# A change to a kernel

A Trainium2 kernel in raw Bass. Each change is traced through the code before it is run; then its result is given, and at the end why.

## The inputs

From the reference program:

~~~python
D_MODEL = 1024
BATCH = 1
SEQ = 256
DEPTH = 2
N_A_LAYERS = DEPTH // 2
N_B_LAYERS = DEPTH - N_A_LAYERS
PLE_DIM = 256
SSM_DIM = D_MODEL
SSM_GROUP_DIM = 16
SSM_GROUPS = SSM_DIM // SSM_GROUP_DIM
SSM_STATE = 64
SSM_CHUNK = 128
N_HEADS = 8
HEAD_DIM = 64
Q_BLOCK = 128
REL_BUCKETS = 32
REL_MAX_EXACT = REL_BUCKETS // 2
REL_MAX_DIST = 128
D_FF = 2816
CONV_WIDTH = 3
NEG_INF = -1e30
EPS = 1e-6
A_HEADS = 8
A_KV_HEADS = 2
A_WIDTH = A_HEADS * HEAD_DIM
A_KV_WIDTH = A_KV_HEADS * HEAD_DIM
IDX_HEADS = 4
IDX_DIM = 64
IDX_SCALE = (IDX_HEADS * IDX_DIM) ** -0.5
TOPK_MAX = 256
POOL_WINDOWS = (2, 4, 8, 16)
POOL_GROUP = 128
POOL_WIDTH = POOL_GROUP * len(POOL_WINDOWS)
EVEN_MIX_WIDTH = A_WIDTH + POOL_WIDTH
EVEN_IN_COLS = A_WIDTH + 2 * A_KV_WIDTH + IDX_HEADS * IDX_DIM + IDX_DIM + IDX_HEADS + POOL_WIDTH
C_HEADS = 16
C_WIDTH = C_HEADS * HEAD_DIM
D_FF_2 = -(-8 * D_MODEL // (3 * 256)) * 256
N_EVEN = (DEPTH + 1) // 2
N_ODD = DEPTH // 2
def setup_inputs(seed=0):
    out = dict(first_inputs(seed))
    for name, value in second_inputs(seed + 1).items():
        if name != "x":
            out[name + "_2"] = value
    return out
def setup_inputs(seed=0):
    import zlib
    import numpy as np
    out = dict(_drawn_inputs(seed))
    spreads = {}
    factors = {'ssm_norm': 3.835,
     'ssm_lambda_re': 8.0,
     'lambda_q1': 3.418,
     'lambda_k1': 4.62,
     'lambda_q2': 2.94,
     'lambda_k2': 4.326,
     'ple_norm': 3.691,
     'ev_q_norm_g_2': 8.0,
     'ev_k_norm_g_2': 8.0}
    for name, (base, spread) in spreads.items():
        noise = np.random.default_rng([zlib.crc32(name.encode()), seed]).standard_normal(out[name].shape)
        drawn = base * np.exp(spread * noise) if base else spread * noise
        out[name] = __import__('jax').numpy.asarray(drawn.astype(out[name].dtype))
    for name, factor in factors.items():
        out[name] = (out[name] * factor).astype(out[name].dtype)
    return out
~~~

## The kernel

This version passes the check below. Parts that the changes do not touch are left out, as marked.

~~~python
import math
from contextlib import ExitStack
import numpy as np
import concourse.bass as bass
from concourse import mybir
P = 128
D = 1024
T = 256
KT = D // P
TT = T // P
FF = 2816
STEPS = FF // (2 * P)
GROUPS, GDIM, STATE = 64, 16, 64
PAIRS = GROUPS // 2
HEADS, HD = 8, 64
SEL = 64
# ... lines 17 to 20 left out
ROUND = 1.5 * 2.0 ** 23
# ... lines 22 to 47 left out
MIX = 15264
class Count:
    def __init__(self, sem):
        self.sem, self.n, self.i, self.per = sem, 0, None, 0
# ... lines 52 to 58 left out
class Counts:
# ... lines 60 to 65 left out
    def up(self, ins, name):
        c = self.of(name)
        c.n += 1
        ins.then_inc(c.sem, 1)
    def up_and_wait(self, ins, name):
        self.up(ins, name)
        self.eng.wait_ge(self.of(name).sem, self.of(name).value())
    def tell(self, name):
        c = self.of(name)
        c.n += 1
        self.eng.sem_inc(c.sem, 1)
    def wait(self, name, k=1):
        c = self.of(name)
        c.n += k
        self.eng.wait_ge(c.sem, c.value())
# ... lines 81 to 87 left out
def program(nc, a, out):
# ... lines 89 to 91 left out
    with ctx:
        def sb(name, shape, dt=f32):
            return ctx.enter_context(nc.sbuf_tensor(name, shape, dt))
# ... lines 95 to 98 left out
        sq = sb("sq", [P, KT, T])
        par = sb("par", [P, N_COLS])
# ... lines 101 to 106 stand in the diff
        with nc.sbuf_tensor("s5_area", [P, 2, 2 * KT, T], f32) as s5_area:
            pass
        opnd = [sb(f"opnd{i}", [P, 2, KT, T], f32r) for i in range(2)] + [opnd_first]
        acc = ctx.enter_context(nc.psum_tensor("acc", [P, 4, 512], f32))
        up = [ctx.enter_context(nc.psum_tensor(f"up{i}", [P, 2, T], f32)) for i in range(2)]
        aux = [ctx.enter_context(nc.psum_tensor(f"aux{i}", [P, 512], f32)) for i in range(2)]
        eps, neg_lam, sub_g, lam_e = little[:, 0:1], little[:, 1:2], little[:, 2:3], little[:, 3:5]
        def pcol(name, lo=0, n=None):
# ... lines 115 to 120 left out
        def sem(name):
            if name not in sems:
                sems[name] = ctx.enter_context(nc.semaphore(name))
            return sems[name]
# ... lines 125 to 127 left out
        dma = {n: sem(f"dma_{n}") for n in DMAS}
        def carve(*sizes):
            at, views = 0, []
# ... lines 131 to 141 left out
        (s_cs, s_sn, s_p, s_c, s_b, s_y, s_tmat, s_prep, s_mag, s_phi, s_e, s_t, s_init) = carve(
            (PAIRS, P), (PAIRS, P), (2, 2, 2 * T), (2, PAIRS, 32), (2, KT, P), (2, T), (P,), (3, PAIRS), (PAIRS,),
            (PAIRS,), (3, PAIRS), (2, 2, 2), (2, 2))
        s_p = s_p.rearrange("p a e (k t) -> p a e k t", k=2)
        s_work = s_y.rearrange("p a (b c) -> p (a b) c", c=PAIRS)
        s_m = s5_area[:, 0].rearrange("p k t -> p (k t)").rearrange(
            "p (m e k t) -> p m e k t", m=4, e=2, k=2)
        s_raw = s5_area[:, 1].rearrange("p k t -> p (k t)").rearrange(
            "p (a b c) -> p a b c", a=4, b=PAIRS)
        (f_u, f_c, f_gg, f_h, f_pe) = carve((4, 258), (4, T), (2, T), (2, T), (4, T))
# ... lines 152 to 163 stand in the diff
        b_hi, b_lo = (v[:, START["w_in"] + 2].rearrange("p (r m c) -> p r m c", r=2, m=KT) for v in (w_hi, w_lo))
        def by_chunk(v):
            return v.rearrange("p e k (c t) -> p e (k c) t", c=2)
        def chunks(v):
            return v.rearrange("p e (c t) -> p e c t", c=2)
        def local(table, n, k):
            return table[:, 2 * n:2 * n + 2].unsqueeze(2).broadcast_to([P, 2, k, P])
        def hi(name):
            return opnd[SET[name]][:, 0]
        def lo(name):
            return opnd[SET[name]][:, 1]
        block = ctx.enter_context(nc.Block())
        @block.sync
        def _(sp):
# ... lines 178 to 197 left out
        def _(pool):
            c = Counts(pool, sem)
            def low_part(s, k=0):
                c.wait("w_hi_ready")
# ... lines 202 to 207 stand in the diff
                low_part(s)
            def sums(n):
                m, r = s_m[:, n % 3], s_m[:, 3]
# ... lines 211 to 213 left out
            def products(n):
                z = s_m[:, n % 3]
                c.wait("s5_scan")
                if n:
# ... lines 218 to 223 stand in the diff
                if n == KT:
# ... lines 225 to 239 left out
            c.wait("pool_in", 2)
            src, dst = e_u, e_pb
            for g in range(4):
                wdt = 2 ** g
                c.up_and_wait(nc.gpsimd.tensor_tensor(dst[:, g:, 16:], src[:, g:, 16:], src[:, g:, 16 - wdt:16 + T - wdt],
                                                      ALU.add), "pool_step")
                src, dst = dst, e_pa if g % 2 == 0 else e_pb
            pool.wait_ge(dma["causal"], 48)
# ... lines 248 to 250 left out
            pool.wait_ge(sem("pool_step"), c.of("pool_step").value())
# ... lines 252 to 254 left out
        def _(act):
# ... lines 256 to 258 left out
            def high_part(s, i=None):
                dyn = 0 if i is None else i
                act.wait_ge(ring_full[s % RING], dyn * 16 + 16 * (s // RING + 1))
                if s >= SPLIT:
                    act.wait_ge(sem("mm_done"), dyn * RING + (s - SPLIT + 1))
                c.up(A(w_hi[:, s % SPLIT], ring[:, s % RING], ACT.Copy), "w_hi_ready")
            def high_parts_to(s):
                while ahead[0] <= min(s, N_SLOTS - 1):
                    high_part(ahead[0])
                    ahead[0] += 1
# ... lines 269 to 273 left out
            def from_psum(name, m, src, buf, scale=1.0):
# ... lines 275 to 277 left out
                c.up_and_wait(A(b, src, ACT.Copy, scale=scale), "act_step")
                c.up(A(hi(name)[:, m], b, ACT.Copy), "hi_ready")
            def rms(tokens=False):
                nc.scalar.preload_act_table_set("natural_log_exp_and_others")
                c.wait("ssq")
                c.up_and_wait(A(rstd[:], aux[1][:, 0:T], ACT.Ln, scale=1.0 / D, bias=eps), "act_step")
                c.up(A(rstd[:], rstd[:], ACT.Exp, scale=-0.5), "rstd")
                if tokens:
                    c.up_and_wait(A(tok[:, 2:4], aux[0][:, 0:2], ACT.Ln, scale=1.0 / D, bias=eps), "act_step")
                    c.up(A(tok[:, 2:4], tok[:, 2:4], ACT.Exp, scale=-0.5), "rstd_tok")
            act.dma_start(s_prep, a["s5_par"]).then_inc(dma["s5_par"], 16)
            act.dma_start(s_tmat, a["tmat"]).then_inc(dma["s5_t"], 16)
# ... lines 290 to 302 left out
            act.dma_start(s_b, a["s5_b"]).then_inc(dma["s5_mat"], 16)
# ... lines 304 to 306 left out
            c.wait("s5_turn")
            c.up(A(w[:, 4], s_phi, ACT.Sin, scale=TWO_PI), "s5_sc")
            c.up(A(w[:, 5], s_phi, ACT.Sin, scale=TWO_PI / 2), "s5_sc")
            c.up(A(s_e[:, 2], w[:, 12], ACT.Sin, scale=TWO_PI), "s5_sc")
# ... lines 311 to 317 stand in the diff
            s5_tables(0)
            c.wait("eps")
            rms()
# ... lines 321 to 324 left out
            act.wait_ge(sem("mm_done"), 3)
            c.up(A(b_hi, s_b, ACT.Copy), "b_hi")
            c.wait("s5_c_ready")
            for m in range(KT):
                act.wait_ge(sem("up_free"), m // 2 + 1)
# ... lines 330 to 336 stand in the diff
                c.up_and_wait(A(s_y[:, 1], s_y[:, 0], ACT.Gelu_apprx_tanh), "act_step")
                c.up(A(hi("s5")[:, m], s_y[:, 1], ACT.Copy), "hi_ready")
# ... lines 339 to 342 left out
            for m in range(KT):
                s = START["glu"] + m
                high_parts_to(s + 2)
                act.wait_ge(sem("mm_done"), s + 1)
# ... lines 347 to 396 left out
            def residual(name, S):
# ... lines 398 to 413 stand in the diff
                c.wait("neg_max")
# ... lines 415 to 419 left out
            def attn_copy(n, at, per):
                nk = n % 2 + 1
                c.wait("at_ps")
                src = up[n % 2][:].rearrange("p a t -> p (a t)").rearrange("p (j k q) -> p j k q", j=per, k=4 // per)
# ... lines 424 to 435 left out
            act.dma_start(d_half, a["halves"]).then_inc(dma["halves"], 16)
# ... lines 437 to 449 stand in the diff
                    attn_copy(n - 3, d_at, 1)
                if n % 2 and 5 <= n < 2 * HEADS + 5:
                    h = (n - 5) // 2
# ... lines 453 to 466 stand in the diff
            ffn(1, "ple1")
            ple(1, ["even"])
# ... lines 469 to 471 left out
            act.dma_start(e_causal, a["causal"]).then_inc(dma["causal"], 16)
            act.dma_start(e_cnt, a["count"]).then_inc(dma["causal"], 16)
# ... lines 474 to 482 stand in the diff
                    softmax_exp(n, e_l, e_st)
# ... lines 484 to 504 left out
            for n in range(STICKS + 5):
                if n < STICKS:
                    c.wait("z_sb")
                    t = k_t[:, n % 2]
                    c.up_and_wait(A(t, k_z[:, n % 4], ACT.Abs), "act_step")
                    c.up_and_wait(A(t, t, ACT.Exp, scale=-1.0), "act_step")
# ... lines 511 to 524 left out
        def _(dve):
            c = Counts(dve, sem)
            V = nc.vector
            def step(ins):
                c.up_and_wait(ins, "dve_step")
            def low_tile(name, m, squares=True):
                c.wait("hi_ready")
# ... lines 532 to 535 left out
            def low_of(name, m, buf):
                c.wait("hi_ready")
                c.up(V.tensor_tensor(lo(name)[:, m], buf[:, m % 2], hi(name)[:, m].bitcast(f32), ALU.subtract),
                     "lo_ready")
            def add_square(m):
                c.wait("sq_ready")
                if m > 1:
                    dve.wait_ge(sem("sq_sum"), c.of("sq_sum").value())
                if m:
                    c.up(V.tensor_tensor(sq[:, 0], sq[:, 0], sq[:, m], ALU.add), "sq_sum")
            def over_rms(dst, u):
                c.up_and_wait(V.tensor_tensor(dst, up[u][:], rstd[:].unsqueeze(1).broadcast_to([P, 2, T]), ALU.mult),
                              "up_free")
# ... lines 549 to 556 left out
            c.up_and_wait(V.tensor_tensor(w[:, 1], lr, w[:, 0], ALU.mult), "s5_mu")
# ... lines 558 to 566 left out
            def s5_turns(g):
                q = slice(8 * g, 8 * g + 8)
                step(V.tensor_tensor(s_cs[:, q], s_tmat.unsqueeze(1).broadcast_to([P, 8, P]),
                                     s_phi[:, q].unsqueeze(2).broadcast_to([P, 8, P]), ALU.mult))
                less_whole_turns(s_sn[:, q], s_cs[:, q], s_sn[:, q])
                c.tell("s5_frac")
            def s5_cosines(g):
                q = slice(8 * g, 8 * g + 8)
# ... lines 575 to 580 stand in the diff
            for m in range(KT):
# ... lines 582 to 598 stand in the diff
                    step(V.tensor_scalar(w[:, 6], w[:, 6], -2.0, 1.0, ALU.mult, ALU.add))
                    step(V.tensor_tensor(w[:, 6], w[:, 6], s_mag, ALU.mult))
                    step(V.tensor_scalar(w[:, 6], w[:, 6], -1.0, None, ALU.add))
# ... lines 602 to 612 left out
                    step(V.tensor_tensor(w[:, 10], w[:, 10], w[:, 11], ALU.subtract))
                    step(V.tensor_tensor(w[:, 10], w[:, 10], w[:, 8], ALU.mult))
# ... lines 615 to 620 stand in the diff
                    fi = w[:, 10].unsqueeze(2).broadcast_to([P, PAIRS, 32])
                    step(V.tensor_tensor(t0, cr, fr, ALU.mult))
                    step(V.tensor_tensor(t1, ci, fi, ALU.mult))
                    step(V.tensor_tensor(s_c[:, 0], t0, t1, ALU.subtract))
                    step(V.tensor_tensor(t0, cr, fi, ALU.mult))
                    step(V.tensor_tensor(t1, ci, fr, ALU.mult))
# ... lines 627 to 645 stand in the diff
            def s5_scans(n):
                z = s_m[:, n % 3]
# ... lines 648 to 665 left out
            def s5_back(n):
                if n:
                    c.wait("s5_y")
                for e in range(2):
# ... lines 670 to 677 stand in the diff
                                                     ALU.mult, ALU.add), "s5_ysum")
            def s5_low(m):
                c.wait("hi_ready")
                c.up(V.tensor_tensor(lo("s5")[:, m], s_y[:, 1], hi("s5")[:, m].bitcast(f32), ALU.subtract), "lo_ready")
# ... lines 682 to 696 left out
            for m in range(KT):
# ... lines 698 to 700 left out
                c.up_and_wait(V.tensor_tensor(x[:, m], x[:, m], f_h[:, 0], ALU.add), "x_ready")
# ... lines 702 to 704 left out
            def ffn(l, end):
# ... lines 706 to 710 left out
                c.wait("rstd")
                def tile(s, k, u, i, n, parity, part):
                    dve.wait_ge(sem("mm_done"), s + k + 1 if i is None else i * 6 + (s + k + 1))
                    us = f_u[:, 0:2, 2:258]
                    if conv:
                        over_rms(us, u)
                        for t in range(2):
# ... lines 718 to 726 left out
                            ins = V.scalar_tensor_tensor(f_c[:, t], f_u[:, t, 0:256], w4[0], f_c[:, t], ALU.mult, ALU.add)
                            if t == 0:
                                c.up_and_wait(ins, "g_ready")
# ... lines 730 to 740 left out
                    c.up_and_wait(V.tensor_tensor(hl, f_h[:, 0], hh.bitcast(f32), ALU.subtract), "h_ready")
# ... lines 742 to 753 left out
                for m in range(KT):
                    if m % 2 == 0:
                        c.wait("acc_bank") if m < KT - 2 else dve.wait_ge(sem("mm_done"), S + 33)
                    c.up_and_wait(V.tensor_tensor(x[:, m], x[:, m], acc[:, m // 2, (m % 2) * T:(m % 2) * T + T],
# ... lines 758 to 767 left out
            def ple(l, ends):
                S = START[f"ple{l}"]
                u0 = BANK[f"ple{l}"]
                c.wait("rstd")
                for g in range(4):
                    b = 2 * (g % 2)
                    dve.wait_ge(sem("mm_done"), S + (0 if g == 0 else g + 1) + 1)
                    over_rms(f_u[:, b:b + 2, 2:258], (u0 + g) % 2)
                    c.tell("ple_u")
                    if g == 0:
                        dve.wait_ge(sem("mm_done"), S + 2)
# ... lines 779 to 781 left out
                    for e in range(2):
                        m = 2 * g + e
                        c.up_and_wait(V.tensor_tensor(x[:, m], x[:, m], f_c[:, b + e], ALU.add), "x_ready")
# ... lines 785 to 791 left out
            def residual(name, S, u0):
                for g in range(4):
                    dve.wait_ge(sem("mm_done"), S + g + 1)
                    for e in range(2):
                        m = 2 * g + e
                        c.up_and_wait(V.tensor_tensor(x[:, m], x[:, m], up[(u0 + g) % 2][:, e], ALU.add), "x_ready")
                        if m:
                            low_tile(name, m - 1)
                    c.tell("up_free")
                low_tile(name, KT - 1)
            def values(s, u, dst, n):
# ... lines 803 to 816 stand in the diff
                L = lbuf[:, b].rearrange("p (c k) -> p c k", c=2)[:, :, 0:nk]
                c.wait("scores")
                S2 = acc[:, 2 * b:2 * b + 2, 0:nk]
                c.up_and_wait(V.scalar_tensor_tensor(L, S2, HD ** -0.5, bias.unsqueeze(1).broadcast_to([P, 2, nk]),
# ... lines 821 to 844 left out
            S, u0 = START["kvq"], BANK["kvq"]
# ... lines 846 to 848 left out
            for g in range(4):
                values(S + g, (u0 + g) % 2, d_v[:, :, g * 256:(g + 1) * 256], 256)
# ... lines 851 to 878 stand in the diff
                                                ALU.mult, ALU.subtract), "lo_ready")
# ... lines 880 to 884 left out
            S, u0 = START["evin"], BANK["evin"]
            c.wait("rstd_tok")
            dve.wait_ge(sem("mm_done"), S + 1)
            for t in range(TT):
                step(V.tensor_scalar(e_v[:, t], up[u0 % 2][:, t, 0:P], tok[:, 2 + t:3 + t], None, ALU.mult))
                step(V.tensor_scalar(e_w[:, t], up[u0 % 2][:, t, P:P + 4], tok[:, 2 + t:3 + t], 1.0 / 16,
                                     ALU.mult, ALU.mult))
# ... lines 892 to 915 stand in the diff
                step(V.tensor_copy(sc, e_causal[:, qb, 0:nk]))
                for h in range(4):
                    rel = acc[:, h, 0:nk]
# ... lines 919 to 932 stand in the diff
                if 1 <= n <= 8:
# ... lines 934 to 941 left out
            S, u0 = START["qkv"], BANK["qkv"]
# ... lines 943 to 946 left out
            c.wait("rstd")
            for n in range(8):
                dve.wait_ge(sem("mm_done"), S + 5 + n)
# ... lines 950 to 978 left out
        def _(pe):
            c = Counts(pe, sem)
            MM = nc.tensor.matmul
# ... lines 982 to 994 left out
            def up_slot(name, s, i=None, fresh=False, tiles=2):
                slot_ready(s, i)
                o = bank(i)
                b = s % SPLIT
                for k in range(KT):
                    if fresh:
                        c.wait("hi_ready")
                        c.wait("lo_ready")
                    for m in range(tiles):
                        w = slice((2 * k + m) * P, (2 * k + m + 1) * P)
                        ins = three(o[:, m], w_hi[:, b, w], w_lo[:, b, w], hi(name)[:, k], lo(name)[:, k],
                                    k == 0 and m == 0, k == KT - 1)
                c.up(ins, "mm_done")
            def token_slot(name, s, fresh=False):
# ... lines 1009 to 1011 left out
                for k in range(KT):
                    if fresh:
                        c.wait("hi_ready")
# ... lines 1015 to 1021 left out
            def down_slot(s, ops, first, last, i=None, each=False):
                slot_ready(s, i)
                b = s % SPLIT
                for m in range(KT):
                    for k in range(2):
                        w = slice((8 * k + m) * P, (8 * k + m + 1) * P)
                        ins = three(acc[:, m // 2, (m % 2) * T:(m % 2) * T + T], w_hi[:, b, w], w_lo[:, b, w],
                                    opnd[1][:, 0, ops + k], opnd[1][:, 1, ops + k],
                                    first and k == 0 and m % 2 == 0, last and k == 1)
# ... lines 1031 to 1038 stand in the diff
                        ins = MM(aux[0][:, t:t + 1], sq[:, 0, t * P:(t + 1) * P], ones[:, 0:1], start=True, stop=True)
                c.up(ins, "ssq")
            pe.wait_ge(dma["par"], 16)
            c.wait("lam_prod")
            c.up(MM(aux[1][:, 0:2], ones, tok[:, 0:2], start=True, stop=True), "lam_sum")
# ... lines 1044 to 1050 stand in the diff
            c.wait("b_lo")
            def s5_in(n):
                m, b = n // 2, n % 2
                if n % 4 == 0:
                    c.wait("u_lo")
# ... lines 1056 to 1063 left out
            def s5_out(n):
                m, b = n // 2, n % 2
                c.wait("s5_out_pool")
                if n % 2 == 0 and m >= 2:
                    c.wait("s5_ysum")
                for part, order in ((0, (0, 1)), (1, (1, 0))):
                    for e in range(2):
                        q = 2 * b + e
                        for k in range(2):
                            ins = MM(aux[m % 2][32 * q:32 * q + 32, 0:T], s_c[:, order[k], 2 * n + e],
                                     s_p[:, part, e, k], start=(part == 0 and k == 0), stop=(part == 1 and k == 1),
# ... lines 1075 to 1089 stand in the diff
            for m in range(KT):
                up_slot("s5", S + m, fresh=(m == 0))
# ... lines 1092 to 1116 left out
            def ple(l):
# ... lines 1118 to 1120 left out
                rms()
                c.wait("pe_ready", 2)
                ins = down_slot(S + 1, 6, True, True)
# ... lines 1124 to 1134 stand in the diff
                if n >= 2:
                    c.wait("at_sb", per)
# ... lines 1137 to 1153 left out
            rms(True)
            token_slot("kv", S + 1)
            token_slot("kv", S + 2)
# ... lines 1157 to 1168 stand in the diff
                h, qb = n // 2, n % 2
                if n >= 2:
# ... lines 1171 to 1176 left out
            def diff_values(h):
                pe.wait_ge(sem("at_sb"), 2 * h + 2)
                if h >= 2:
# ... lines 1180 to 1196 stand in the diff
            assert used[0] == BANK["wo"]
            for g in range(4):
# ... lines 1199 to 1201 left out
            S = START["evin"]
# ... lines 1203 to 1226 stand in the diff
            def even_scores(n):
                h, qb = n // 2, n % 2
# ... lines 1229 to 1236 left out
            for n in range(8 + 4):
# ... lines 1238 to 1241 left out
                if n >= 5 and n % 2:
                    h = (n - 5) // 2
                    pe.wait_ge(sem("at_sb"), at0 + 4 * (h + 1))
                    if h >= 2:
                        pe.wait_ge(sem("hi_ready"), KT * UNIT["mixed"] + h - 1)
                    for e in range(2):
                        o = aux[h % 2][HD * e:HD * e + HD]
                        at = e_at[:, 2 * (h % 2) + e]
# ... lines 1250 to 1276 left out
            for n in range(STICKS + 4):
# ... lines 1278 to 1293 left out
                if n >= 4:
# ... lines 1295 to 1297 left out
                    if h % 2 == 0 and m >= 2:
                        pe.wait_ge(sem("hi_ready"), KT * UNIT["stick"] + m - 1)
# ... lines 1300 to 1310 left out
def _up(*cols):
    w = np.concatenate(cols, axis=1)
    if w.shape[1] < 256:
        w = np.pad(w, ((0, 0), (0, 256 - w.shape[1])))
    return w.reshape(KT, P, 256).transpose(1, 0, 2).reshape(P, 2048)
# ... lines 1316 to 1326 left out
def _stream(i):
# ... lines 1328 to 1341 left out
    s += [_up(c) for c in _pieces(i["attn_w_o"][0])] + ffn(1) + ple(1)
    w = i["ev_w_in_2"][0]
# ... lines 1344 to 1350 stand in the diff
    s += _ffn_slots(i["ffn_w1_2"][0], i["ffn_w3_2"][0], i["ffn_w2_2"][0])
# ... lines 1352 to 1427 left out
~~~

## The check

Each version is built for the chip and then run in the instruction-level simulator with its race detector on. The run must end, and the outputs must be finite and agree with the reference within bounds. A version can fail by a data race, a semaphore race, a deadlock, NaN or inf, wrong values, a read of memory that it has not written, or a refusal by the build. The simulator fills memory that was never written with NaN and refuses most reads of bytes that still belong to an earlier tile.

## Change 1, to the kernel above

~~~diff
--- before.py
+++ after.py
@@ -101,6 +101,8 @@
         rstd = sb("rstd", [P, T])
         tok = sb("tok", [P, 4])
         little = sb("little", [P, 8])
+        with nc.sbuf_tensor("mix_r", [P, MIX], f32r) as mix_r:
+            pass
         mix = sb("mix", [P, MIX])
         with nc.sbuf_tensor("opnd_first", [P, 2, KT, T], f32r) as opnd_first:
             pass
@@ -152,12 +154,20 @@
         (d_k, d_q, d_v, d_bias, d_tmp, d_sq, d_l, d_a, d_at, d_st, d_half) = carve(
             (KT, T), (KT, T), (TT, D), (HEADS, T), (3, 2 * T), (2, 2 * T), (2, 2 * T), (2, T),
             (2, 2 * T), (64,), (P,))
+        at = KT * T * 2 + TT * D + HEADS * T + 5 * 2 * T
+        d_sq_r = mix_r[:, at:at + 4 * T].rearrange("p (a b) -> p a b", a=2)
+        at += 2 * 2 * T + 2 * T + 2 * 2 * T + 64 + P
+        d_half_r = mix_r[:, at:at + P]
         d_oh = mix[0:33, 0:384 + HEADS]
         (e_v, e_k, e_q, e_pl, e_tmp, e_sq, e_l, e_a, e_at, e_mask, e_causal, e_w, e_rel, e_st, e_m8,
          e_out, e_cnt, e_pw, e_half, e_u, e_pa) = carve(
             (TT, P), (T,), (4, T), (3, T), (3, 2 * T), (2, 2 * T), (2, 2 * T), (2, 2 * T), (4, 2 * T),
             (2, T), (2, T), (TT, 4), (T,), (64,), (8,), (2, T), (4, T), (4, P), (P,),
             (4, 16 + T), (4, 16 + T))
+        at = 256 + 256 + 4 * T + 3 * T + 5 * 2 * T
+        e_sq_r = mix_r[:, at:at + 4 * T].rearrange("p (a b) -> p a b", a=2)
+        at += 2 * 2 * T
+        e_half_r = mix_r[:, at:at + P]
         e_pb = e_tmp.rearrange("p a b -> p (a b)")[:, 0:4 * (16 + T)].rearrange("p (a b) -> p a b", a=4)
         (k_k, k_q, k_v, k_mask, k_tri, k_z, k_t, k_b, k_a, k_out) = carve(
             (KT, T), (KT, T), (TT, D), (384,), (P,), (4, 384), (2, 384), (2, 384), (2, 384), (2, T))
@@ -202,6 +212,16 @@
                 r, b = (s + k) % RING, (s + k) % SPLIT
                 c.up(nc.gpsimd.tensor_tensor(w_lo[:, b], ring[:, r], w_hi[:, b].bitcast(f32), ALU.subtract),
                      "w_ready")
+            c.wait("s5_turn")
+            pool.wait_ge(dma["s5_t"], 16)
+            for g in range(2, 4):
+                q = slice(8 * g, 8 * g + 8)
+                c.up_and_wait(nc.gpsimd.tensor_tensor(s_cs[:, q], s_tmat.unsqueeze(1).broadcast_to([P, 8, P]),
+                                                      s_phi[:, q].unsqueeze(2).broadcast_to([P, 8, P]), ALU.mult),
+                              "pool_step")
+                c.up_and_wait(nc.gpsimd.tensor_scalar(s_sn[:, q], s_cs[:, q], ROUND, -ROUND, ALU.add, ALU.add),
+                              "pool_step")
+                c.up(nc.gpsimd.tensor_tensor(s_sn[:, q], s_cs[:, q], s_sn[:, q], ALU.subtract), "s5_frac_pool")
             c.wait("w_hi_ready")
             c.wait("w_ready")
             for s in range(1, START["glu"]):
@@ -218,6 +238,11 @@
                     c.wait("s5_y_cos")
                 c.up(nc.gpsimd.tensor_tensor(by_chunk(s_p[:, 0]), local(s_cs, n, 4), by_chunk(z), ALU.mult),
                      "s5_out_pool")
+                if n:
+                    c.wait("s5_y")
+                c.up(nc.gpsimd.tensor_tensor(chunks(s_p[:, 1, :, 1]), local(s_sn, n, 2), chunks(z[:, :, 1]), ALU.mult),
+                     "s5_out_pool")
+            c.wait("s5_tables", 4)
             for n in range(2 * KT + 1):
                 if n < 2 * KT:
                     sums(n)
@@ -311,7 +336,7 @@
             c.up(A(w[:, 13], w[:, 12], ACT.Sin, scale=TWO_PI / 2), "s5_sc")
             def s5_tables(g):
                 q = slice(8 * g, 8 * g + 8)
-                c.wait("s5_frac")
+                c.wait("s5_frac" if g < 2 else "s5_frac_pool")
                 c.up_and_wait(A(s_cs[:, q], s_sn[:, q], ACT.Sin, scale=TWO_PI / 2), "s5_sin")
                 c.up(A(s_sn[:, q], s_sn[:, q], ACT.Sin, scale=TWO_PI), "s5_sin")
                 c.up(A(s_cs[:, q], s_cs[:, q], ACT.Square), "s5_half")
@@ -330,7 +355,7 @@
                 c.up(A(hi("s5")[:, m], sq[:, m], ACT.Copy), "u_hi")
             high_parts_to(START["glu"])
             for m in range(KT):
-                if m == KT - 1:
+                if m == KT - 2:
                     act.wait_ge(sem("s5_bu"), 2 * KT)
                     high_parts_to(START["glu"] + SPLIT - 1)
                 c.wait("s5_ysum")
@@ -398,16 +423,21 @@
                 for m in range(KT):
                     high_parts_to(S + m // 2 + 2)
                     operand_tile(name, m)
-            def head_norms(n, count, raw, sqb, first):
+            def head_norms(n, count, raw, sqb, sq_r, first, banks):
                 if n < count:
                     if n >= 2:
                         act.wait_ge(sem("qk_ready"), first + n - 1)
                     c.wait("hn_raw")
-                    c.up(A(sqb[:, n % 2], raw[:, n % 3], ACT.Square), "hn_sq")
+                    c.up_and_wait(A(sqb[:, n % 2], raw[:, n % 3], ACT.Square), "act_step")
+                    if n:
+                        act.wait_ge(sem("hn_ssq"), first + n)
+                    c.up(A(sq_r[:, 0], sqb[:, n % 2], ACT.Copy), "hn_sq")
                 if 1 <= n <= count:
                     b = sqb[:, (n - 1) % 2]
                     c.wait("hn_ssq")
-                    c.up_and_wait(A(b, acc[:, (n - 1) % 2], ACT.Ln, scale=1.0 / HD, bias=eps), "hn_ln")
+                    dve_read = sem("hn_lo")
+                    act.wait_ge(dve_read, first + n)
+                    c.up_and_wait(A(b, banks[(n - 1) % 2], ACT.Ln, scale=1.0 / HD, bias=eps), "hn_ln")
                     c.up(A(b, b, ACT.Exp, scale=-0.5), "hn_rstd")
             def softmax_exp(n, lbuf, st):
                 nk = P * (n % 2 + 1)
@@ -437,13 +467,15 @@
             c.wait("bias_sb")
             act.dma_start(a["scratch"], d_sq[0:HEADS, 0, 0:384].unsqueeze(1).broadcast_to([HEADS, P, 384])).then_inc(dma["bias_w"], 16)
             rms(True)
+            act.wait_ge(dma["halves"], 16)
+            c.up(A(d_half_r, d_half, ACT.Copy), "half_r")
             act.wait_ge(dma["bias_w"], 16)
             act.dma_start(d_bias, a["scratch_toeplitz"]).then_inc(dma["bias_r"], 16)
             for n in range(8 + 1):
                 high_parts_to(S + 4 + n + 2)
-                head_norms(n, 8, d_tmp, d_sq, 0)
+                head_norms(n, 8, d_tmp, d_sq, d_sq_r, 0, [acc[:, 0], acc[:, 1]])
             high_parts_to(S + 14)
-            for n in range(2 * HEADS + 7):
+            for n in range(2 * HEADS + 9):
                 if n < 2 * HEADS:
                     softmax_exp(n, d_l, d_st)
                 if 3 <= n < 2 * HEADS + 3:
@@ -453,14 +485,14 @@
                     c.wait("pv")
                     c.up(A(sq[:, h], aux[h % 2][:, 0:T], ACT.Copy), "o_raw")
                     c.up(A(d_q[:, h], aux[h % 2][:, 0:T], ACT.Square), "o_sq")
-                if n % 2 and n >= 7:
-                    h = (n - 7) // 2
+                if n % 2 == 0 and 8 <= n < 2 * HEADS + 8:
+                    h = n // 2 - 4
                     c.wait("o_ssq")
                     c.up_and_wait(A(d_q[:, h], aux[h % 2][:, T:2 * T], ACT.Ln, scale=1.0 / P, bias=eps), "o_ln")
                     c.up(A(d_q[:, h], d_q[:, h], ACT.Exp, scale=-0.5), "o_rstd")
-                if n % 2 == 0 and n >= 8:
+                if n % 2 == 0 and n >= 10:
                     c.wait("o_norm")
-                    c.up(A(hi("diff")[:, n // 2 - 4], sq[:, n // 2 - 4], ACT.Copy, scale=sub_g), "hi_ready")
+                    c.up(A(hi("diff")[:, n // 2 - 5], sq[:, n // 2 - 5], ACT.Copy, scale=sub_g), "hi_ready")
             residual("ffn1", START["wo"])
             act.dma_start(f_pe[:, 0:2], a["p1"]).then_inc(dma["pe1"], 16)
             pe_operand(1)
@@ -474,9 +506,11 @@
             act.dma_start(e_pw, a["pool_w"]).then_inc(dma["causal"], 16)
             act.dma_start(e_half, a["halves"]).then_inc(dma["halves"], 16)
             rms(True)
+            act.wait_ge(dma["halves"], 32)
+            c.up(A(e_half_r, e_half, ACT.Copy), "half_r")
             for n in range(3 + 1):
-                high_parts_to(S + 1 + n + 2)
-                head_norms(n, 3, e_tmp, e_sq, 8)
+                high_parts_to(S + (3, 5, 6, 8)[n])
+                head_norms(n, 3, e_tmp, e_sq, e_sq_r, 8, [aux[0][:], aux[1][:]])
             high_parts_to(S + 9)
             for n in range(8 + 5):
                 if n < 8:
@@ -575,6 +609,10 @@
                 c.wait("s5_half")
                 step(V.tensor_scalar(s_cs[:, q], s_cs[:, q], -2.0, 1.0, ALU.mult, ALU.add))
                 c.tell("s5_tables")
+            def s5_u_low(g):
+                c.wait("u_hi", 2)
+                q = slice(2 * g, 2 * g + 2)
+                c.up(V.tensor_tensor(lo("s5")[:, q], sq[:, q], hi("s5")[:, q].bitcast(f32), ALU.subtract), "u_lo")
             dve.wait_ge(dma["s5_t"], 16)
             s5_turns(0)
             dve.wait_ge(dma["x"], 16)
@@ -582,17 +620,15 @@
                 low_tile("ssm", m, squares=False)
             c.wait("w_hi_ready")
             c.up(V.tensor_tensor(w_lo[:, 0], ring[:, 0], w_hi[:, 0].bitcast(f32), ALU.subtract), "w_ready")
-            for m in range(KT):
-                add_square(m)
+            c.wait("sq_ready", KT)
+            for h in (4, 2, 1):
+                c.up_and_wait(V.tensor_tensor(sq[:, 0:h], sq[:, 0:h], sq[:, h:2 * h], ALU.add), "sq_sum")
             s5_turns(1)
             c.wait("lam_exp")
             step(V.tensor_tensor(neg_lam, little[:, 4:5], little[:, 3:4], ALU.subtract))
             step(V.tensor_scalar(neg_lam, neg_lam, -LAM_INIT, None, ALU.add))
-            s5_turns(2)
-            s5_turns(3)
-            c.wait("rstd")
             for s in range(4):
-                if s == 2:
+                if s == 0:
                     c.wait("mag")
                     c.wait("s5_sc", 4)
                     step(V.tensor_tensor(w[:, 6], w[:, 5], w[:, 5], ALU.mult))
@@ -615,6 +651,9 @@
                     step(V.tensor_tensor(w[:, 13], w[:, 13], w[:, 13], ALU.mult))
                     step(V.tensor_scalar(s_e[:, 0], w[:, 13], -2.0, 1.0, ALU.mult, ALU.add))
                     step(V.tensor_scalar(s_e[:, 1], s_e[:, 2], -1.0, None, ALU.mult))
+                    c.wait("rstd")
+                if s == 2:
+                    s5_cosines(0)
                     dve.wait_ge(dma["s5_c"], 16)
                     cr, ci, t0, t1 = (s_raw[:, k] for k in range(4))
                     fr = w[:, 9].unsqueeze(2).broadcast_to([P, PAIRS, 32])
@@ -627,19 +666,21 @@
                     c.up_and_wait(V.tensor_tensor(s_c[:, 1], t0, t1, ALU.add), "s5_c_ready")
                 dve.wait_ge(sem("mm_done"), START["w_in"] + s + 1)
                 over_rms(sq[:, 2 * s:2 * s + 2], s % 2)
-            c.wait("b_hi")
-            c.up(V.tensor_tensor(b_lo, s_b, b_hi.bitcast(f32), ALU.subtract), "b_lo")
-            for g in range(4):
-                c.wait("u_hi", 2)
-                q = slice(2 * g, 2 * g + 2)
-                c.up(V.tensor_tensor(lo("s5")[:, q], sq[:, q], hi("s5")[:, q].bitcast(f32), ALU.subtract), "u_lo")
-                s5_cosines(g)
+                if s == 2:
+                    s5_cosines(1)
+                    c.wait("b_hi")
+                    c.up(V.tensor_tensor(b_lo, s_b, b_hi.bitcast(f32), ALU.subtract), "b_lo")
+                    s5_u_low(0)
+            for g in range(1, 4):
+                s5_u_low(g)
+                if g > 1:
+                    s5_cosines(g)
             def s5_products(n):
                 c.wait("s5_bu")
                 if n:
                     c.wait("s5_sum", 2)
                 if n >= 3:
-                    c.wait("s5_out_pool")
+                    c.wait("s5_out_pool", 2)
                 bu = acc[:, 2 * (n % 2):2 * (n % 2) + 2].rearrange("p e (k t) -> p e k t", t=P)
                 c.up(V.tensor_tensor(by_chunk(s_m[:, n % 3]), local(s_cs, n, 4), bu, ALU.mult), "s5_prod")
                 c.up(V.tensor_tensor(by_chunk(s_m[:, 3]), local(s_sn, n, 4), bu, ALU.mult), "s5_prod")
@@ -670,8 +711,6 @@
                     c.up(V.scalar_tensor_tensor(chunks(s_p[:, 1, e, 0].unsqueeze(1))[:, 0],
                                                 chunks(s_m[:, n % 3, e, 0].unsqueeze(1))[:, 0], -1.0,
                                                 local(s_sn, n, 2)[:, e], ALU.mult, ALU.mult), "s5_out_dve")
-                c.up(V.tensor_tensor(chunks(s_p[:, 1, :, 1]), local(s_sn, n, 2), chunks(s_m[:, n % 3, :, 1]), ALU.mult),
-                     "s5_out_dve")
             def s5_output(m):
                 dve.wait_ge(sem("s5_y"), 2 * m + 2)
                 c.up_and_wait(V.scalar_tensor_tensor(s_y[:, 0], sq[:, m], pcol("dskip", m, 1), aux[m % 2][:, 0:T],
@@ -803,14 +842,14 @@
                 dve.wait_ge(sem("mm_done"), s + 1)
                 for t in range(TT):
                     step(V.tensor_scalar(dst[:, t], up[u][:, t, 0:n], tok[:, 2 + t:3 + t], None, ALU.mult))
-            def head_norm(n, count, S, u0, tmp, last):
-                if n < count:
-                    dve.wait_ge(sem("mm_done"), S + n + 1)
-                    over_rms(tmp[:, n % 3].rearrange("p (a t) -> p a t", a=2), (u0 + n) % 2)
-                    c.tell("hn_raw")
-                if n >= 2:
-                    c.wait("hn_rstd")
-                    last(n - 2)
+            def head_raw(n, s, u, tmp, sqb, sq_r, normed=None):
+                dve.wait_ge(sem("mm_done"), s + 1)
+                over_rms(tmp[:, n % 3].rearrange("p (a t) -> p a t", a=2), u)
+                c.tell("hn_raw")
+                if normed and n >= 2:
+                    normed(n - 2)
+                c.wait("hn_sq")
+                c.up(V.tensor_tensor(sq_r[:, 1], sqb[:, n % 2], sq_r[:, 0].bitcast(f32), ALU.subtract), "hn_lo")
             def softmax_head(n, lbuf, st, bias):
                 nk = P * (n % 2 + 1)
                 b = n % 2
@@ -851,28 +890,32 @@
                 c.tell("up_free")
             c.wait("rstd")
             def diff_normed(n):
+                c.wait("hn_rstd")
                 dst = (d_k if n % 2 == 0 else d_q)[:, 2 * (n // 2):2 * (n // 2) + 2]
                 c.up_and_wait(V.scalar_tensor_tensor(dst, d_tmp[:, n % 3].rearrange("p (a t) -> p a t", a=2),
                                                      pcol("qk", n % 2, 1),
                                                      d_sq[:, n % 2].rearrange("p (a t) -> p a t", a=2),
                                                      ALU.mult, ALU.mult), "qk_ready")
             for n in range(8 + 2):
-                head_norm(n, 8, S + 4, u0 + 4, d_tmp, diff_normed)
+                if n < 8:
+                    head_raw(n, S + 4 + n, (u0 + 4 + n) % 2, d_tmp, d_sq, d_sq_r, diff_normed)
+                else:
+                    diff_normed(n - 2)
             dve.wait_ge(dma["bias_r"], 16)
-            for n in range(2 * HEADS + 7):
+            for n in range(2 * HEADS + 9):
                 if n < 2 * HEADS:
                     h = n // 2
                     bias = d_bias[:, h, 0:T] if n % 2 else d_bias[:, h, P:T]
                     softmax_head(n, d_l, d_st, bias)
                 if 1 <= n <= 2 * HEADS:
                     softmax_tail(n - 1, d_l, d_a, d_st, True)
-                if n % 2 and n >= 7:
-                    h = (n - 7) // 2
+                if n % 2 and n >= 9:
+                    h = (n - 9) // 2
                     c.wait("o_raw")
                     c.wait("o_rstd")
                     c.up(V.tensor_tensor(sq[:, h], sq[:, h], d_q[:, h], ALU.mult), "o_norm")
-                if n % 2 == 0 and n >= 8:
-                    h = n // 2 - 4
+                if n % 2 == 0 and n >= 10:
+                    h = n // 2 - 5
                     dve.wait_ge(sem("o_norm"), h + 1)
                     c.wait("hi_ready")
                     c.up(V.scalar_tensor_tensor(lo("diff")[:, h], sq[:, h], sub_g, hi("diff")[:, h].bitcast(f32),
@@ -892,24 +935,20 @@
             c.tell("up_free")
             c.wait("rstd")
             def even_normed(n):
+                c.wait("hn_rstd")
                 src = e_tmp[:, n % 3].rearrange("p (a t) -> p a t", a=2)
                 bc = e_sq[:, n % 2].rearrange("p (a t) -> p a t", a=2)
                 if n == 0:
-                    step(V.tensor_copy(e_pl[:, 0], src[:, 1]))
                     c.up_and_wait(V.scalar_tensor_tensor(e_k, src[:, 0], pcol("evqk", 0, 1), bc[:, 0],
                                                          ALU.mult, ALU.mult), "qk_ready")
                 else:
                     c.up_and_wait(V.scalar_tensor_tensor(e_q[:, 2 * n - 2:2 * n], src, pcol("evqk", 1, 1), bc,
                                                          ALU.mult, ALU.mult), "qk_ready")
-            for n in range(3 + 2):
-                head_norm(n, 3, S + 1, u0 + 1, e_tmp, even_normed)
-            for b in (e_u, e_pa, e_pb):
-                step(V.memset(b[:, :, 0:16], 0.0))
-            dve.wait_ge(sem("mm_done"), S + 5)
-            over_rms(e_pl[:, 1:3], (u0 + 4) % 2)
-            c.tell("idx_ready")
-            dve.wait_ge(dma["causal"], 48)
-            for qb in range(2):
+            def pooled_slot(g):
+                dve.wait_ge(sem("mm_done"), S + 6 + g)
+                over_rms(e_u[:, 2 * g:2 * g + 2, 16:], (u0 + 5 + g) % 2)
+                c.tell("pool_in")
+            def index(qb, between):
                 nk = P * (qb + 1)
                 sc = e_mask[:, qb, 0:nk]
                 c.wait("idx_ps")
@@ -919,14 +958,28 @@
                     step(V.tensor_scalar(e_rel[:, 0:nk], rel, 0.0, e_w[:, qb, h:h + 1], ALU.max, ALU.mult))
                     step(V.tensor_tensor(sc, sc, e_rel[:, 0:nk], ALU.add))
                 c.tell("idx_read")
-                dve.wait_ge(sem("mm_done"), S + 6 + qb)
-                over_rms(e_u[:, 2 * qb:2 * qb + 2, 16:], (u0 + 5 + qb) % 2)
-                c.tell("pool_in")
-                for _ in range(SEL // 8):
+                for r in range(SEL // 8):
                     step(V.max(e_m8, sc))
                     step(V.match_replace(sc, e_m8, sc, TAKEN))
+                    if r in between:
+                        between[r]()
                 step(V.tensor_scalar(sc, sc, TAKEN / 2, NEG, ALU.is_gt, ALU.mult))
                 step(V.tensor_tensor(sc, sc, e_causal[:, qb, 0:nk], ALU.add))
+            def raw(n, s):
+                head_raw(n, S + s, (u0 + s) % 2, e_tmp, e_sq, e_sq_r)
+            raw(0, 1)
+            step(V.tensor_copy(e_pl[:, 0], e_tmp[:, 0, T:2 * T]))
+            for b in (e_u, e_pa):
+                step(V.memset(b[:, :, 0:16], 0.0))
+            dve.wait_ge(sem("mm_done"), S + 3)
+            over_rms(e_pl[:, 1:3], (u0 + 2) % 2)
+            c.tell("idx_ready")
+            dve.wait_ge(dma["causal"], 48)
+            index(0, {3: lambda: raw(1, 3), 6: lambda: even_normed(0)})
+            index(1, {1: lambda: raw(2, 4), 3: lambda: even_normed(1), 5: lambda: pooled_slot(0)})
+            even_normed(2)
+            step(V.memset(e_pb[:, :, 0:16], 0.0))
+            pooled_slot(1)
             for n in range(8 + 4):
                 if n < 8:
                     softmax_head(n, e_l, e_st, e_mask[:, n % 2, 0:P * (n % 2 + 1)])
@@ -1031,8 +1084,8 @@
                     if each and m % 2 and m < KT - 1:
                         c.up(ins, "acc_bank")
                 return ins
-            def rms(tokens=False):
-                c.wait("sq_sum", KT - 1)
+            def rms(tokens=False, adds=KT - 1):
+                c.wait("sq_sum", adds)
                 ins = MM(aux[1][:, 0:T], ones, sq[:, 0], start=True, stop=True)
                 if tokens:
                     for t in range(TT):
@@ -1044,7 +1097,7 @@
             S = START["w_in"]
             up_slot("ssm", S, fresh=True)
             c.wait("lam_exp")
-            rms()
+            rms(adds=3)
             up_slot("ssm", S + 1)
             up_slot("ssm", S + 2)
             up_slot("ssm", S + 3)
@@ -1075,15 +1128,14 @@
                                      tile_position=(0, 32 * q), skip_group_check=True)
                     if part == 0:
                         c.up(ins, "s5_y_cos")
-                        c.wait("s5_out_dve", 3)
+                        c.wait("s5_out_dve", 2)
+                        c.wait("s5_out_pool")
                 c.up(ins, "s5_y")
             s5_in(0)
             s5_in(1)
             for n in range(2 * KT + 1):
                 if n + 2 < 2 * KT:
                     s5_in(n + 2)
-                if n == 0:
-                    c.wait("s5_tables", 4)
                 if n:
                     s5_out(n - 1)
             S = START["glu"]
@@ -1124,11 +1176,13 @@
                 c.up(ins, "mm_done")
                 for g in range(1, 4):
                     up_slot(f"ple{l}", S + g + 1)
-            def head_stats(n, sqb, half):
+            def head_stats(n, sq_r, half_r, banks):
                 c.wait("hn_sq")
+                c.wait("hn_lo")
                 if n >= 2:
                     c.wait("hn_ln")
-                c.up(MM(acc[:, n % 2], half, sqb[:, n % 2], start=True, stop=True), "hn_ssq")
+                MM(banks[n % 2], half_r, sq_r[:, 0], start=True, stop=False, skip_group_check=True)
+                c.up(MM(banks[n % 2], half_r, sq_r[:, 1], start=False, stop=True, skip_group_check=True), "hn_ssq")
             def transposes(n, abuf, per):
                 nk = n % 2 + 1
                 c.wait("probs")
@@ -1157,12 +1211,12 @@
             token_slot("kv", S + 3)
             c.wait("hi_ready", 8)
             c.wait("lo_ready", 8)
-            pe.wait_ge(dma["halves"], 16)
+            c.wait("half_r")
             for n in range(8 + 1):
                 if n < 8:
                     up_slot("kv" if n % 2 == 0 else "q", S + 4 + n)
                 if n >= 1:
-                    head_stats(n - 1, d_sq, d_half)
+                    head_stats(n - 1, d_sq_r, d_half_r, [acc[:, 0], acc[:, 1]])
             c.wait("hn_ln", 2)
             c.wait("qk_ready", 8)
             def diff_scores(n):
@@ -1180,17 +1234,17 @@
                     pe.wait_ge(sem("o_ln"), h - 1)
                 ins = head_values(h, aux[h % 2], d_v[:, :, h * P:(h + 1) * P], d_at[:, h % 2], P)
                 c.up(ins, "pv")
-            for n in range(2 * HEADS + 5):
+            for n in range(2 * HEADS + 6):
                 if n < 2 * HEADS:
                     diff_scores(n)
                 if 3 <= n < 2 * HEADS + 3:
                     transposes(n - 3, d_a, 1)
-                if n % 2 and n >= 5:
-                    diff_values((n - 5) // 2)
-                if n % 2 == 0 and n >= 6:
-                    h = n // 2 - 3
+                if n % 2 and n >= 7:
+                    h = (n - 7) // 2
                     c.wait("o_sq")
                     c.up(MM(aux[h % 2][:, T:2 * T], ones, d_q[:, h], start=True, stop=True), "o_ssq")
+                if n % 2 and 5 <= n < 2 * HEADS + 5:
+                    diff_values((n - 5) // 2)
             c.wait("scores_read", 2)
             c.wait("at_sb", 2)
             S = START["wo"]
@@ -1203,24 +1257,29 @@
             assert used[0] == BANK["evin"]
             token_slot("even", S, fresh=True)
             rms(True)
-            pe.wait_ge(dma["halves"], 32)
-            for n in range(4):
-                up_slot("even", S + 1 + n)
-                if n:
-                    head_stats(n - 1, e_sq, e_half)
-            c.wait("hn_ln", 2)
-            c.wait("idx_ready")
-            c.wait("qk_ready")
-            for qb in range(2):
-                if qb:
-                    c.wait("idx_read")
+            c.wait("half_r")
+            banks = [aux[0][:], aux[1][:]]
+            up_slot("even", S + 1)
+            up_slot("even", S + 2)
+            head_stats(0, e_sq_r, e_half_r, banks)
+            def index_scores(qb):
+                c.wait("idx_read" if qb else "idx_ready")
                 for h in range(4):
                     r = slice(HD * (h % 2), HD * (h % 2) + HD)
                     ins = MM(acc[:, h, 0:P * (qb + 1)],
                              e_pl[r, 1 + h // 2, qb * P:(qb + 1) * P], e_pl[r, 0, 0:P * (qb + 1)],
                              start=True, stop=True)
                 c.up(ins, "idx_ps")
-                up_slot("even", S + 5 + qb)
+            index_scores(0)
+            up_slot("even", S + 3)
+            index_scores(1)
+            up_slot("even", S + 4)
+            head_stats(1, e_sq_r, e_half_r, banks)
+            up_slot("even", S + 5)
+            head_stats(2, e_sq_r, e_half_r, banks)
+            up_slot("even", S + 6)
+            c.wait("hn_ln", 2)
+            c.wait("qk_ready")
             c.wait("qk_ready", 2)
             c.wait("idx_read")
             pe.wait_ge(sem("up_free"), BANK["evout"])
@@ -1344,7 +1403,7 @@
     q, k, v, qi, ki, wi, u = (w[:, a:b] for a, b in [(0, 512), (512, 640), (640, 768), (768, 1024), (1024, 1088),
                                                      (1088, 1092), (1092, 1604)])
     q = np.concatenate([q[:, c * 64:(c + 1) * 64] for t in range(4) for c in (t, t + 4)], axis=1)
-    s += [_up(v, wi), _up(k, ki, ki), _up(q[:, :256]), _up(q[:, 256:]), _up(qi), _up(u[:, :256]), _up(u[:, 256:])]
+    s += [_up(v, wi), _up(k, ki, ki), _up(qi), _up(q[:, :256]), _up(q[:, 256:]), _up(u[:, :256]), _up(u[:, 256:])]
     w = i["ev_w_out_2"][0]
     w = np.concatenate([w[c * 64:(c + 1) * 64] for t in range(4) for c in (t, t + 4)] + [w[512:]], axis=0)
     s += [_up(c) for c in _pieces(w)]
~~~

### Trace

1. The diff in order.
- Adds `mix_r`, an f32r name for the bytes of `mix`.
- Adds views `d_sq_r`, `d_half_r`, `e_sq_r`, `e_half_r`.
- Pool computes the turns for g=2,3 (`s_cs`, `s_sn`, semaphore `s5_frac_pool`), takes the `s_p[:,1,:,1]` product, and waits on `s5_tables`.
- ACT picks its frac semaphore, does the early high parts at `KT - 2`, splits head squares into `sq_r[:,0]`, and shifts the diff loop to `2*HEADS+9`.
- DVE gets `s5_u_low`, a tree sum of `sq`, the mag block at s=0, `head_raw`, and a new even-layer order with `index`.
- PE gets `adds=3`, new waits in `s5_out`, f32r `head_stats` in two matmuls, and reordered diff and even loops.
- The even weight slots are reordered, qi ahead of q.

2. Do the views land right? Diff: `at` = 4096+2048+2048+2560 = 10752, the start of `d_l`; `d_sq_r` takes its 1024 columns exactly. Adding 1024+512+1024+64+128 gives 13504, just past `d_half`, so `d_half_r` is 13504..13632, below 15264 and in no other d view. Even: 256+256+1024+768+2560 = 4864 = start of `e_l`; `e_half_r` is at 5888, the start of `e_a`. Softmax first writes `e_l` after `scores`, which PE raises only after all `head_stats`. No live tile is overlapped.

3. Who writes the new bytes first? `c.up(A(d_half_r, d_half...), "half_r")` follows `act.wait_ge(dma["halves"], 16)`, the even one 32; PE does `c.wait("half_r")` twice. `sq_r[:,0]` is written by ACT (`hn_sq`), `sq_r[:,1]` by DVE (`hn_lo`), and PE waits for both. Closed.

4. Pool turns. `s_phi` is covered by `s5_turn`, `s_tmat` by `dma["s5_t"]`. The first two ops use `up_and_wait`, so each dependent op waits; the third signals `s5_frac_pool` at 1 and 2, which ACT awaits for g=2,3. All operands are SBUF, legal for GpSimd. The in-place `s_sn` finishes before ACT overwrites `s_cs`.

5. Tree sum: `c.wait("sq_ready", KT)`, then h=4,2,1 with a wait after each, three increments; PE uses `adds=3`. Later `add_square` uses `c.of("sq_sum").value()`, so its count follows. An absolute count in omitted lines cannot be seen.

6. DVE order in s5. Could `s5_cosines(1)` block `over_rms` s=3 for ever? It needs `s5_half` 2 from ACT's table group 1. The printed lines around ACT's u_hi loop run directly from `up_free` to `u_hi` to `high_parts_to`, and later tables are not printed there; they belong to omitted lines before `act.wait_ge(sem("mm_done"), 3)`. On that reading no cycle: mm_done 3 needs only `over_rms` 0, and rstd is waited for at the end of s=0. The mag block's inputs (`s5_sc` four times) are issued by ACT before table 0.

7. Is `u_lo` early a hazard? `s_raw` is `s5_area[:,1]`, the second operand buffer's memory. The last reader of `s_raw` is the op that raises `s5_c_ready` with `up_and_wait`, before `s5_u_low(0)` on the same engine. ACT waits on that semaphore too. `b_lo` is written after DVE has waited mm_done for slot 2, and after `b_hi`. Closed.

8. Moved product. Pool at n: product one after `s5_scan` and `s5_y_cos`; product two after `s5_y` ≥ n, meaning `s5_out(n-1)` finished reading `s_p[:,1]`. Increments are 2 per n. DVE at n=3 waits 2, at n=15 waits 26 = products(12), and `s_m` slot 15%3=0 was last used by n=12. PE waits pool once before the cosine part and once before the sine part, with two DVE increments, one per e. The counts close.

9. The `s5_tables` wait left PE for Pool. Pool reads `s_cs` and `s_sn`, so the wait is now where the reader is; DVE writes the cosines in its own order. PE reads neither `s_cs` nor `s_sn`, and the `s_p` it reads sits behind Pool's and DVE's semaphores.

10. ACT at m=6 waits `s5_bu` ≥ 16. PE issues `s5_in(15)` at its n=13, before `s5_out(12)`, so it does not depend on ACT's m=6 work. The b_hi bytes are overwritten only afterwards.

11. Head norms, diff. n=0: raw, Square, Copy, DVE low, PE stats 0. n=1: ACT waits `hn_ssq` ≥ 1 before overwriting `sq_r[:,0]`; PE stats 0 had itself waited for `hn_lo`, and DVE overwrites `sq_r[:,1]` only after the new `hn_sq`. Ln over `sqb` waits `hn_lo` ≥ n. n=2: Square into slot 0 waits `qk_ready` ≥ 1; DVE runs `normed(0)` before waiting on `hn_sq`, so there is no cycle. n=7: `normed(5)`, then 6 and 7 in the tail. `hn_ln` on PE totals 6+2 = 8.

12. Diff attention. PE n=7: ssq 0, values 1. PE n=9: ssq 1, then values 2 waits `o_ln` ≥ 1, which ACT raises at n=8 from ssq 0. ACT's n=9 `pv` follows. DVE n=9 takes `o_rstd` 0; at n=10 DVE waits `hi_ready`, which ACT issues at n=10 after ln 1, fed by ssq 1 that precedes values 2. Last: ssq 7 at PE 21, ln 7 at ACT 22, norm 7 at DVE 23, hi and lo at 24. All ranges include those. Values(h) and ACT's reads share an aux bank, but `o_ln` separates them, satisfying the Trainium skill's "PSUM — Partial Sum Buffer" rule to guard by bank.

13. Even order. Slots: S+1 k/ki, S+2 qi, S+3 and S+4 q, S+5 and S+6 u. DVE waits mm_done S+2, S+3, S+4, S+5, S+6, S+7 with banks u0+1..u0+6, in slot order, so `up_free` stays in order. PE: stats 0, index 0, S+3, index 1 (`idx_read` 1), S+4, stats 1 (raw(1) at r=3 needs only S+3), S+5, stats 2 (raw(2) needs S+4), S+6. ACT n=2 needs `qk_ready` 9, from `even_normed(0)` at r=6. ACT n=3 high part S+8 needs work before stats 2 or S+6 at latest under a small `SPLIT`; PE reaches both. No cycle in printed lines; `RING` and Pool's low-part placement are omitted.

14. `e_pb` overlays `e_tmp` through column 1088, including slot 2's first 64. Its memset comes after `even_normed(2)`, and ACT's Square had finished through `hn_sq`. Pool starts only at `pool_in` 2, told after that memset. `e_pl[:,0]` copies slot 0's second half before `idx_ready`.

15. PSUM for stats in even: aux[0]/aux[1] were read by ACT's `rms(True)`, whose Ln ops are waited for before `hn_sq`. Two accumulating matmuls use start True then False on a bank with no other open group; index scores use acc. hi+lo in f32r keeps the sum's precision.

16. Forecast: no fault follows from the printed lines. The riskiest new access is `sq_r[:,0]` overwritten while PE or DVE may still read it, closed by `act.wait_ge(sem("hn_ssq"), first + n)`. The remaining doubt is in omitted counts and ring depth.

Verdict before the run: it passes the check (chance of passing: 80 in 100).

### Result

The version passed the check.

## Why change 1 passed

A near version deadlocked:

~~~text
DeadlockException: Deadlock detected!
simulate(): machine quiescent with 8 timeline(s) still parked — deadlock:
  Core 0: ACT waits for DVE, DVE waits for ACT.
  The program has branches, so an instruction said to be still to come may never run.
  Core 0: ACT is stuck at I-852 (EventSemaphore, just before kernel.py:431): qk_ready (Sem172) is 0 and must be >= 1. DVE I-3443 (TensorScalarPtr, kernel.py:892) would add 1, but comes 1 instruction after I-3441, where DVE is stuck; 10 more instructions would add to it.
[cut]
~~~

From that version to this one:

~~~diff
--- before.py
+++ after.py
@@ -843,8 +843,10 @@
                 for t in range(TT):
                     step(V.tensor_scalar(dst[:, t], up[u][:, t, 0:n], tok[:, 2 + t:3 + t], None, ALU.mult))
-            def head_raw(n, s, u, tmp, sqb, sq_r):
+            def head_raw(n, s, u, tmp, sqb, sq_r, normed=None):
                 dve.wait_ge(sem("mm_done"), s + 1)
                 over_rms(tmp[:, n % 3].rearrange("p (a t) -> p a t", a=2), u)
                 c.tell("hn_raw")
+                if normed and n >= 2:
+                    normed(n - 2)
                 c.wait("hn_sq")
                 c.up(V.tensor_tensor(sq_r[:, 1], sqb[:, n % 2], sq_r[:, 0].bitcast(f32), ALU.subtract), "hn_lo")
@@ -889,4 +891,5 @@
             c.wait("rstd")
             def diff_normed(n):
+                c.wait("hn_rstd")
                 dst = (d_k if n % 2 == 0 else d_q)[:, 2 * (n // 2):2 * (n // 2) + 2]
                 c.up_and_wait(V.scalar_tensor_tensor(dst, d_tmp[:, n % 3].rearrange("p (a t) -> p a t", a=2),
@@ -896,7 +899,6 @@
             for n in range(8 + 2):
                 if n < 8:
-                    head_raw(n, S + 4 + n, (u0 + 4 + n) % 2, d_tmp, d_sq, d_sq_r)
-                if n >= 2:
-                    c.wait("hn_rstd")
+                    head_raw(n, S + 4 + n, (u0 + 4 + n) % 2, d_tmp, d_sq, d_sq_r, diff_normed)
+                else:
                     diff_normed(n - 2)
             dve.wait_ge(dma["bias_r"], 16)
~~~

The likeliest place to break was the head-norm handshake between ACT and DVE at n=2.

ACT runs `act.wait_ge(sem("qk_ready"), first + n - 1)`, which needs 1, before it squares into slot 0 and raises the third `hn_sq`. DVE needs that third `hn_sq` for its low part. In the passing version `head_raw` calls `normed(n - 2)` ahead of `c.wait("hn_sq")`. So `diff_normed(0)` raises `qk_ready` to 1 first. Its `c.wait("hn_rstd")` is met by ACT's n=1 trip.

The near version called `diff_normed` only after `head_raw` had returned. DVE would not raise `qk_ready` until `hn_sq` reached 3, and ACT would not raise `hn_sq` until `qk_ready` reached 1. The message shows ACT stuck with `qk_ready` at 0, needing 1, and DVE stuck at I-3441, before I-3443, which would add it. It does not name DVE's semaphore; `hn_sq` is the likely one.

The even layer passes no `normed`, but `even_normed(0)` at r=6 of `index(0)` precedes `raw(2, 4)`, so the same cycle is absent.

The deciding rule comes from the code: an increment must not stand behind a wait that depends on it. The message confirms this for the near version.

The trace in hindsight. Step 11 decided it. It gives the n=2 wait `qk_ready` ≥ 1 and says DVE "runs `normed(0)` before waiting on `hn_sq`", exactly the order the near version lacked. Step 13 does the same for the even layer, with `qk_ready` 9.

The recount holds: 10752, 13504, 4864 and 5888 for the views; 26 in step 8; 6+2 = 8 in step 11; PE 21, ACT 22, DVE 23 and 24 in step 12.

Steps 5, 6, 7 and 13 lean on left-out lines: absolute `sq_sum` counts, the calls of later `s5_tables`, the `SET` map, and `RING` with `SPLIT`. The pass settles those doubts for the simulator; a chip run is not run.

To carry over. When a change adds a wait for another engine's result inside a double-buffered loop, find the first trip that reuses a buffer and check that the increment freeing it is issued before the new wait.
